# Hybrid sequence mixer: RWKV, gated delta-rule, forgetting and differential attention heads

A Trainium2 kernel in Tile, and a series of changes to it. Each change is traced through the code, then its result is given.

The kernel splits the normalized input into high and low parts, multiplies it by the input weights, and runs four kinds of mixer for each step `j`, after which the gated results go through the output projection. Each mixer is a Python generator; a small scheduler resumes them by an estimated TensorE time `pe[0]`, and names in `done` decide which code may be issued next. TensorE follows that issue order, while the other engines are scheduled by priority bands, and Tile adds the semaphores from the accesses to each tile. PSUM is handed out by `bank` as single-bank tiles under tags such as `acc`, `sc`, `cr` and `cg`. `inverses` builds triangular inverses from 32-wide blocks, and `rwkv_chain` and `gdn_chain` carry the recurrent state over the chunks.

## The inputs

The reference program's inputs, by name, type and shape:

~~~text
x: float32 [1, 512, 2048]
norm_g: float32 [1, 2048]
w_in: float32 [1, 2048, 16544]
w_out: float32 [1, 4096, 2048]
rwkv_mu: float32 [1, 3200]
rwkv_w0: float32 [1, 1024]
rwkv_w_up: float32 [1, 64, 1024]
rwkv_a0: float32 [1, 1024]
rwkv_a_up: float32 [1, 64, 1024]
rwkv_k_k: float32 [1, 1024]
rwkv_k_a: float32 [1, 1024]
rwkv_r_k: float32 [1, 16, 64]
rwkv_ln_g: float32 [1, 1024]
rwkv_ln_b: float32 [1, 1024]
fox_q_g: float32 [1, 64]
fox_k_g: float32 [1, 64]
fox_f_b: float32 [1, 16]
gdn_conv: float32 [1, 4, 3072]
gdn_a_log: float32 [1, 8]
gdn_dt_bias: float32 [1, 8]
gdn_norm_g: float32 [1, 128]
diff_q_g: float32 [1, 64]
diff_k_g: float32 [1, 64]
diff_lq1: float32 [1, 64]
diff_lk1: float32 [1, 64]
diff_lq2: float32 [1, 64]
diff_lk2: float32 [1, 64]
diff_subln_g: float32 [1, 128]
~~~

## The kernel

This version passes the check below. Parts that the changes do not touch are left out, as marked.

~~~python
import heapq
import math
from contextlib import ExitStack
import concourse.bass as bass
import concourse.tile as tile
from concourse import mybir
from concourse._compat import with_exitstack
from concourse.masks import make_identity
F32 = mybir.dt.float32
F32R = mybir.dt.float32r
BF16 = mybir.dt.bfloat16
I32 = mybir.dt.int32
AF = mybir.ActivationFunctionType
ALU = mybir.AluOpType
AX = mybir.AxisListType
PSUM = bass.MemoryType.PSUM
DRAM = bass.MemoryType.DRAM
P = 128
T = 512
NT = T // P
D = 2048
KT = D // P
G = 1024
NJ = G // P
C = 64
R_ = C + 2
EW = 2 * R_
NCH = T // C
MT = 4 * NJ
# ... lines 30 to 35 left out
BIG = 1.0e30
SLACK = 1.25
PRIO_CHAIN = 0
PRIO_W = 1_000_000
PRIO_EVAC = 2_000_000
PRIO_MIX = 4_000_000
PRIO_FILL = 6_000_000
PRIO_GEMM = 8_000_000
@with_exitstack
def hybrid_kernel(ctx: ExitStack, tc: tile.TileContext, ins, out, steps=tuple(range(NJ)), ydbg=None, tail=True):
    nc = tc.nc
    TT = nc.vector.tensor_tensor
    TS = nc.vector.tensor_scalar
    STT = nc.vector.scalar_tensor_tensor
    ACT = nc.scalar.activation
    pe = [0.0]
    def MM(o, a, b, side=1, **kw):
        n, m = math.prod(b.shape[1:]), math.prod(a.shape[1:])
        if a.dtype == F32:
            pe[0] += 4 * max(n, m, 32) / 2400 / side
        else:
            pe[0] += max(n, 256 if a.dtype == F32R else 128) / 2400 / side
        return nc.tensor.matmul(o, a, b, **kw)
    def transpose(o, a):
        pe[0] += 0.108
        return nc.tensor.transpose(o, a, ident)
    prio = {}
    def band(base):
        for b, (lo, hi) in list(prio.items()):
            if band.cur == b:
                prio[b] = (lo, tc.cur_priority)
        band.cur = base
        tc.cur_priority = prio.setdefault(base, (base, base))[1]
# ... lines 69 to 72 left out
    cp = ctx.enter_context(tc.tile_pool(name="cp", bufs=1))
    wp = ctx.enter_context(tc.tile_pool(name="wp", bufs=1))
    dr = ctx.enter_context(tc.tile_pool(name="dr", bufs=1, space=DRAM))
    pa = ctx.enter_context(tc.tile_pool(name="pa", bufs=1, space=PSUM))
# ... lines 77 to 79 left out
    def bank(tag, name, hold):
        n = len(banks[tag])
        held[name] = tag, taken[tag] % n
        banks[tag][taken[tag] % n] = pe[0] + SLACK * hold
        taken[tag] += 1
        return pa.tile([P, T], F32, name=name, tag=tag, bufs=n)
    def release(name, wait):
        tag, i = held[name]
        banks[tag][i] = pe[0] + SLACK * wait
    def free(tag, n=1):
        while True:
            b = banks[tag]
            t = max(b[(taken[tag] + i) % len(b)] for i in range(n))
            if t <= pe[0]:
                return
            yield min(t - pe[0], 1.0)
# ... lines 96 to 99 left out
    def until(*what):
        while what not in done:
            yield 0.5
    def pacc(name):
        return bank("acc", name, 0.0)
    def psc(name, hold=2.0):
        return bank("sc", name, hold)
    def ptr(name, hold=2.0):
        return bank("tr", name, hold)
    def ppo(name, hold=2.0):
        return bank("po", name, hold)
    hp_cm = tc.tile_pool(name="hp", bufs=1, side="right")
    hp = hp_cm.__enter__()
    xp_cm = tc.tile_pool(name="xp", bufs=1)
    mp = xp_cm.__enter__()
    band(PRIO_W)
    ident = cp.tile([P, P], F32, name="ident")
    make_identity(nc, ident)
    identb = cp.tile([P, P], BF16, name="identb")
    nc.vector.tensor_copy(identb, ident)
    def rsqrt_in(src, y, q, h):
        TS(y.bitcast(I32), src.bitcast(I32), 1, None, op0=ALU.logical_shift_right)
        TS(y.bitcast(I32), y.bitcast(I32), -1.0, float(0x5F3759DF), op0=ALU.mult, op1=ALU.add)
        TS(h, src, -0.5, None, op0=ALU.mult)
        for _ in range(3):
            TT(q, y, y, op=ALU.mult)
            TT(q, q, h, op=ALU.mult)
            STT(y, q, 1.5, y, op0=ALU.add, op1=ALU.mult)
    def rsqrt(pool, src, n, user, j):
        y, q, h = [pool.tile([P, n], F32, name=f"{v}_{user}{j}", tag=f"{v}_{user}", bufs=1)
                   for v in ("rsy", "rsq", "rsh")]
        rsqrt_in(src, y, q, h)
        return y
    w_in_v = w_in.rearrange("(k p) n -> p k n", p=P)
    def load_tm(wr, part, ca, cb):
        wv = wr.rearrange("p (k n) -> p k n", n=256)
        ks = slice(part * 4, part * 4 + 4)
        nc.sync.dma_start(wv[:, :, 0:P], w_in_v[:, ks, ca:ca + P])
        nc.sync.dma_start(wv[:, :, P:256], w_in_v[:, ks, cb:cb + P])
    def mm_tm(accs, t, part, wh, wl, ks=range(4), paired=False):
        o = accs[t // 2][:, (t % 2) * 256:(t % 2) * 256 + 256]
        ts_ = slice(t * P, (t + 1) * P)
        if paired:
            for k4 in ks:
                k = part * 4 + k4
                sl = slice(k4 * 256, (k4 + 1) * 256)
                MM(o, hh[:, k, ts_], wh[:, sl], start=(k == 0 and t % 2 == 0), stop=False)
                MM(o, hh[:, k, ts_], wl[:, sl], start=False, stop=False)
                MM(o, hl[:, k, ts_], wh[:, sl], start=False, stop=(k == KT - 1 and t % 2 == 1))
            return
        for k4 in ks:
            k = part * 4 + k4
            sl = slice(k4 * 256, (k4 + 1) * 256)
            MM(o, hh[:, k, ts_], wh[:, sl], start=(k == 0 and t % 2 == 0), stop=False)
            MM(o, hl[:, k, ts_], wh[:, sl], start=False, stop=False)
        for k4 in ks:
            k = part * 4 + k4
            sl = slice(k4 * 256, (k4 + 1) * 256)
            MM(o, hh[:, k, ts_], wl[:, sl], start=False, stop=(k == KT - 1 and t % 2 == 1))
    hh = hp.tile([P, KT, T], F32R, name="hh")
    hl = hp.tile([P, KT, T], F32R, name="hl")
    hp.tile([P, 120], F32, name="pad")
    xs = [mp.tile([P, D], F32, name=f"x{t}") for t in range(NT)]
    gB = mp.tile([P, D], F32, name="gB")
    w0 = []
    def load_x(t):
        n = D // 2 if t == 0 else D
        for i in range(0, D, n):
            nc.sync.dma_start(xs[t][:, i:i + n], x[t * P:(t + 1) * P, i:i + n])
    load_x(0)
    nc.sync.dma_start(gB, ins["norm_g"].to_broadcast([P, D]))
    for part in range(4):
        if part == 2:
            load_x(1)
        wr = wp.tile([P, 1024], F32, name=f"w0r{part}", tag="wr", bufs=3) if part < 2 else \
            mp.tile([P, 1024], F32, name=f"w0r{part}")
        load_tm(wr, part, FOX0 + 2 * G, DIFF0 + 2 * G)
        w0.append((wr, mp.tile([P, 1024], F32R, name=f"w0h{part}"), mp.tile([P, 1024], F32R, name=f"w0l{part}")))
# ... lines 178 to 180 left out
    ssx = mp.tile([P, NT], F32, name="ssx")
    for t in range(NT):
        band(PRIO_W)
        sq = mp.tile([P, D], F32, name=f"xsq{t}", tag="xsq", bufs=1)
# ... lines 185 to 191 left out
        st = mp.tile([P, 4], F32, name=f"xst{t}", tag="xst", bufs=1)
# ... lines 193 to 214 left out
    ones = cp.tile([P, P], F32, name="ones")
    nc.gpsimd.memset(ones, 1.0)
    tri = cp.tile([P, P], F32, name="tri")
    nc.gpsimd.affine_select(out=tri, in_=ones, pattern=[[1, P]], compare_op=ALU.is_ge,
                            fill=0.0, base=0, channel_multiplier=-1)
    sgt = cp.tile([P, P], F32, name="sgt")
    nc.gpsimd.affine_select(out=sgt, in_=ones, pattern=[[-1, P]], compare_op=ALU.is_gt,
                            fill=0.0, base=0, channel_multiplier=1)
    zb = mp.tile([P, P], BF16, name="zb")
    nc.gpsimd.memset(zb, 0.0)
    negm_q = cp.tile([P, P], BF16, name="negm_q")
    nc.gpsimd.affine_select(out=negm_q, in_=zb, pattern=[[-1, P]], compare_op=ALU.is_ge,
                            fill=-BIG, base=0, channel_multiplier=1)
    mask2 = cp.tile([P, P], F32, name="mask2")
# ... lines 229 to 234 left out
    bones = mp.tile([P, P], F32, name="bones")
# ... lines 236 to 238 left out
    bonesr = cp.tile([P, P], F32R, name="bonesr")
    nc.gpsimd.tensor_copy(bonesr, bones)
    scanm = cp.tile([P, T], BF16, name="scanm")
    nc.gpsimd.memset(scanm, 1.0)
    nc.gpsimd.memset(scanm.rearrange("p (c t) -> p c t", t=C)[:, :, 0:1], 0.0)
    al = cp.tile([P, T], F32, name="al")
    disti = mp.tile([P, T], I32, name="disti")
# ... lines 246 to 250 left out
    mp_cm = tc.tile_pool(name="mp", bufs=1)
    mp = mp_cm.__enter__()
    lcp_cm = tc.tile_pool(name="lcp", bufs=1, side="right")
    lcp = lcp_cm.__enter__()
    wcount = [0]
    WN = 1024
    def wsplit(wr, n=WN):
        wh = wp.tile([P, WN], F32R, name=f"wh{wcount[0]}", tag="wh", bufs=2)
        wcount[0] += 1
        wl = wp.tile([P, WN], F32R, name=f"wl{wcount[0]}", tag="wl", bufs=2)
        nc.scalar.copy(wh[:, 0:n], wr[:, 0:n])
        TT(wl[:, 0:n], wr[:, 0:n], wh[:, 0:n].bitcast(F32), op=ALU.subtract)
        return wh, wl
    def wtile():
        return wp.tile([P, WN], F32, name=f"wr{wcount[0]}", tag="wr", bufs=3)
# ... lines 266 to 286 left out
    def gemm_tm(ca, cb, name, evac, need, late=False):
# ... lines 288 to 291 left out
        for part, b in order:
            if part not in ws:
                band(PRIO_W)
                wr = wtile()
                load_tm(wr, part, ca, cb)
                ws[part] = wsplit(wr)
            for t in (2 * b, 2 * b + 1):
                for k4 in (0, 2):
                    band(PRIO_GEMM)
                    if accs is None:
                        accs = [pacc(f"acc_{name}_{i}") for i in range(2)]
                    mm_tm(accs, t, part, *ws[part], (k4, k4 + 1), name.startswith("fqk"))
                    yield
            if part == 3:
                yield need
                band(PRIO_EVAC)
                evac(b, accs[b])
    ydr = [dr.tile([P, T], F32, name=f"ydr{m}") for m in range(MT)]
    def put_y(m, y):
        nc.sync.dma_start(ydr[m], y)
        if ydbg is not None:
            nc.sync.dma_start(ydbg[m], y)
    def mix(acc, i, dst):
        ACT(dst, acc, AF.Copy, scale=omu[:, i:i + 1])
        STT(dst[:, 1:T], acc[:, 0:T - 1], vec("rwkv_mu", i), dst[:, 1:T], op0=ALU.mult, op1=ALU.add)
# ... lines 317 to 340 left out
    vec1 = cp.tile([P, P], F32, name="vec1")
    vec2 = cp.tile([P, P], F32, name="vec2")
    omu = cp.tile([P, 25], F32, name="omu")
    w0h = cp.tile([P, 16], F32, name="w0h")
    ka2 = cp.tile([P, 16], F32, name="ka2")
    gain = cp.tile([P, 4], F32, name="gain")
    sub8 = cp.tile([P, 1], F32, name="sub8")
    ls = cp.tile([P, 2], F32, name="ls")
    nlam = cp.tile([P, 1], F32, name="nlam")
    lor = [cp.tile([P, T], F32R, name=f"lor{i}") for i in range(2)]
    beta = cp.tile([P, NT, 8], F32, name="beta")
    gg = cp.tile([P, NT * 8], F32, name="gg")
    gcs = cp.tile([P, NT * 8], F32, name="gcs")
    gcx = cp.tile([P, 4, NT * 8], F32, name="gcx")
    cdr = dr.tile([16, T], F32, name="cdr")
    gcd = dr.tile([NT, 8, P], F32, name="gcd")
    eg = cp.tile([P, 3, NT, 8], F32, name="eg")
    eg_neg = cp.tile([P, NT, 8], F32, name="eg_neg")
    alog = cp.tile([P, 8], F32, name="alog")
    fbias = cp.tile([P, 24], F32, name="fbias")
    def vec(name, i=0):
        return vec1[:, at[name] + i:at[name] + i + 1]
    def convw(tap, n):
        return vec2[:, tap * 24 + n:tap * 24 + n + 1]
# ... lines 365 to 378 left out
    def gates_gemm():
# ... lines 380 to 384 left out
        whl = wp.tile([P, WN], F32R, name="whl", tag="wh", bufs=2)
# ... lines 386 to 397 left out
    def gates(fab0):
        fold = mp.tile([C, 32], F32, name="fold", tag="at", bufs=4)
# ... lines 400 to 403 left out
        fab = mp.tile([P, NT, 32], F32, name="fab", tag="at", bufs=4)
# ... lines 405 to 409 left out
        e1 = mp.tile([P, NT, 24], F32, name="e1", tag="at", bufs=4)
        STT(e1, fa, -1.0, fa, op0=ALU.mult, op1=ALU.min)
        ACT(e1, e1, AF.Exp)
        e2 = mp.tile([P, NT, 24], F32, name="e2", tag="at", bufs=4)
# ... lines 414 to 416 left out
        s2 = mp.tile([P, NT, 24], F32, name="s2", tag="tmp", bufs=2)
# ... lines 418 to 422 left out
        lf = mp.tile([P, NT, 24], F32, name="lf", tag="at", bufs=4)
# ... lines 424 to 430 left out
        lf_c = mp.tile([P, NT, 16], F32, name="lf_c", tag="at", bufs=4)
# ... lines 432 to 453 left out
        cf = mp.tile([P, NT, 16], F32, name="cf", tag="at", bufs=4)
# ... lines 455 to 461 left out
        gct = mp.tile([C, P], F32, name="gct", tag="at", bufs=4)
        nc.vector.tensor_copy(gct[32:64], pct[32:64, 0:P])
        nc.gpsimd.dma_start(gcd.rearrange("t h s -> (t h) s"), gct[32:64])
        ncf = mp.tile([16, T], F32, name="ncf", tag="at", bufs=4)
# ... lines 466 to 470 left out
        lq = mp.tile([P, 4, C], F32, name="lq", tag="at", bufs=4)
        for i, name in enumerate(("diff_lq1", "diff_lk1", "diff_lq2", "diff_lk2")):
            nc.gpsimd.dma_start(lq[:, i, :], ins[name].to_broadcast([P, C]))
        lprod = mp.tile([P, 2, C], F32, name="lprod", tag="at", bufs=4)
# ... lines 475 to 481 left out
    def rwkv_evac(j, i, acc):
        s = "rkv"[i]
        if s == "v":
            t = mp.tile([P, T], F32, name=f"rw_{s}{j}", tag="bon", bufs=2)
        else:
            t = lcp.tile([P, T], F32, name=f"rw_{s}{j}", tag="lc", bufs=8)
        mix(acc, 8 * i + j, t)
        return t
    def rwkv_local(j, res, st):
# ... lines 491 to 501 left out
        lw = lcp.tile([P, T], F32, name=f"lw{j}", tag="lc", bufs=8)
        ACT(lw, pw, AF.Tanh, scale=0.5, bias=w0h[:, j:j + 1])
        ta = lcp.tile([P, T], F32, name=f"ta{j}", tag="lc", bufs=8)
# ... lines 505 to 511 left out
        E1 = lcp.tile([P, NCH, C + 1], F32, name=f"E1_{j}", tag="lc", bufs=8)
        nc.gpsimd.memset(E1[:, :, 0:1], 1.0)
        ACT(E1[:, :, 1:C + 1], lwv, AF.Exp)
        Wc = mp.tile([P, NCH], F32, name=f"Wc{j}", tag="Wc", bufs=2)
        nc.gpsimd.tensor_copy(Wc, E1[:, :, C])
        E2 = lcp.tile([P, T], F32, name=f"E2_{j}", tag="lc", bufs=8)
        ACT(E2, lw, AF.Exp, scale=-1.0)
        yield 1.6
        kk = lcp.tile([P, T], F32, name=f"kk{j}", tag="lc", bufs=8)
        ACT(kk, km, AF.Copy, scale=vec("rwkv_k_k", j))
        cv = lambda t: t.rearrange("p (c t) -> p c t", t=C)
        BK = mp.tile([P, NCH, 2, C], F32, name=f"BK{j}", tag="BK", bufs=1)
        t1 = lcp.tile([P, T], F32, name=f"t1_{j}", tag="lc", bufs=8)
# ... lines 525 to 536 left out
        nr = mp.tile([P, NT, 2], F32, name=f"nr{j}", tag="nr", bufs=1)
        TS(nr, pn[:, 0:8].rearrange("p (t h) -> p t h", h=2), 1e-6, None, op0=ALU.add)
        nc.vector.reciprocal(nr, nr)
        NV = mp.tile([P, NCH, 2], F32, name=f"NV{j}", tag="NV", bufs=2)
# ... lines 541 to 545 left out
        blk = dr.tile([NB, 32, 32], F32, name=f"blk{j}", tag="blk", bufs=2)
        st.update(AR=AR, ET=ET, BKt=BKt, ZV=ZV, W=Wc, bon=vm, blk=blk)
        for q in range(2):
            yield from until("rwkv_half", j - 1, q)
            qs = slice(4 * q, 4 * q + 4)
            A_ = mp.tile([P, 4, 2, C], F32, name=f"AR{j}_{q}", tag=f"AR{q}", bufs=1)
            TT(A_[:, :, 0, :], cv(kk)[:, qs], E1[:, qs, 0:C], op=ALU.mult)
            TT(A_[:, :, 1, :], cv(rm)[:, qs], E1[:, qs, 1:C + 1], op=ALU.mult)
            yield 2.0
            yield from free("sc", 2)
            E_ = mp.tile([P, 4, 2, EW], F32, name=f"ET{j}_{q}", tag=f"ET{q}", bufs=1)
            nc.gpsimd.memset(E_[:, :, :, C:R_], 0.0)
            pse = [psc(f"pA{j}_{q}_{h}", 6.5) for h in range(2)]
            for i in range(4):
                for h in range(2):
                    hs = slice(h * C, (h + 1) * C)
                    MM(pse[h][:, i * P:(i + 1) * P], BK[hs, 4 * q + i].rearrange("p a t -> p (a t)"),
                       A_[hs, i].rearrange("p a t -> p (a t)"), start=True, stop=True)
            for i in range(4):
                for h in range(2):
                    out_ = E_[:, i, h, :].rearrange("p (a t) -> p a t", t=R_)[:, :, 0:C]
                    STT(out_, pse[h][:, i * P:(i + 1) * P].rearrange("p (a t) -> p a t", t=C),
                        NV[:, 4 * q + i, h:h + 1], mask2.rearrange("p (a t) -> p a t", t=C),
                        op0=ALU.mult, op1=ALU.mult)
            for h in range(2):
                rs = slice(32 * h, 32 * h + 32)
                b0 = 16 * h + 8 * q
                nc.gpsimd.dma_start(blk[b0:b0 + 8].rearrange("c s t -> s c t"),
                                    E_[rs, :, :, rs].rearrange("p c h t -> p (c h) t"))
            AR.append(A_)
            ET.append(E_)
            if q:
                done.add(("ET", j))
            yield 2.4
            B_ = mp.tile([P, 4, 2, C], F32, name=f"BKt{j}_{q}", tag=f"BKt{q}", bufs=1)
# ... lines 581 to 587 left out
            if q:
                done.add(("BK", j))
        yield from free("tr")
        pt = ptr(f"pV{j}", 2.5)
        for t in range(NT):
            transpose(pt[:, t * P:(t + 1) * P], vm[:, t * P:(t + 1) * P])
        ptv = pt.rearrange("p (t f) -> p t f", f=P)
        for q in range(2):
            Z_ = mp.tile([P, 4, P], F32, name=f"ZV{j}_{q}", tag=f"ZV{q}", bufs=1)
            nc.gpsimd.memset(Z_[0:C], 0.0)
            nc.scalar.copy(Z_[C:P, 0::2, :], ptv[0:C, 2 * q:2 * q + 2])
            nc.scalar.copy(Z_[C:P, 1::2, :], ptv[C:P, 2 * q:2 * q + 2])
            ZV.append(Z_)
        th = lcp.tile([P, T], F32R, name=f"th{j}", tag="lc", bufs=8)
        tl = lcp.tile([P, T], F32R, name=f"tl{j}", tag="lc", bufs=8)
        nc.scalar.copy(th, ta)
        TT(tl, ta, th.bitcast(F32), op=ALU.subtract)
        yield 2.5
        yield from free("sc")
        pb = psc(f"pb{j}", 2.2)
        MM(pb, bonesr, th, start=True, stop=False)
        MM(pb, bonesr, tl, start=False, stop=True)
        TT(vm, pb, vm, op=ALU.mult)
        done.add(("rwkv_local", j))
    def rwkv_chain(j, st, XT):
        yt = mp.tile([P, NT, P], F32, name=f"yt{j}", tag="yt", bufs=1)
        Sb = mp.tile([P, P], F32, name=f"Sb{j}", tag="Sb", bufs=1)
        nc.gpsimd.memset(Sb, 0.0)
        rs = mp.tile([P, P], F32, name=f"rs{j}", tag="rs", bufs=1)
        nc.gpsimd.memset(rs[C:P], 0.0)
        Wc = st["W"]
        for c in range(NCH):
            AR, ET, BKt, ZV = (st[n][c // 4][:, c % 4] for n in ("AR", "ET", "BKt", "ZV"))
            yield from free("cr")
            ps = bank("cr", f"pC{j}_{c}", 1.0e9)
            for h in range(2):
                hs = slice(h * C, (h + 1) * C)
                MM(ps[0:R_, P + h * C:P + (h + 1) * C], ET[:, h, 0:R_], ZV[:, hs], start=True, stop=True)
            if c:
                MM(ps[:, 0:P], AR.rearrange("p a t -> p (a t)"), Sb, start=True, stop=True)
            nc.scalar.copy(rs[0:C], ps[0:C, P:2 * P])
            yield 2.4
            y = yt[(c % 2) * C:(c % 2 + 1) * C, c // 2, :]
            if c:
                band(PRIO_CHAIN)
                TT(rs[0:C], rs[0:C], ps[0:C, 0:P], op=ALU.add)
                band(PRIO_MIX)
                nc.scalar.copy(y, ps[C:P, 0:P])
            for h in range(2):
                hs = slice(h * C, (h + 1) * C)
                MM(ps[0:R_, 2 * P + h * C:2 * P + (h + 1) * C], ET[:, h, 0:R_], rs[:, hs], start=True, stop=True)
            yield 2.0
            band(PRIO_CHAIN)
            nc.vector.tensor_copy(ZV[0:C, :], ps[0:C, 2 * P:3 * P])
            band(PRIO_MIX)
            for h in range(2):
                hs = slice(h * C, (h + 1) * C)
                MM(ps[C:P, 3 * P + h * C:3 * P + (h + 1) * C], ET[:, h, R_:R_ + C], ZV[:, hs], start=True, stop=True)
            if c < NCH - 1:
                for h in range(2):
                    hs = slice(h * C, (h + 1) * C)
                    MM(ps[hs, P:P + C], BKt[:, h], ZV[:, hs], side=2, start=True, stop=True)
            pe[0] += 0.2
            if c < NCH - 1:
                band(PRIO_CHAIN)
                W = Wc[:, c:c + 1]
                tS = mp.tile([P, C], F32, name=f"tS{j}_{c}", tag="tS", bufs=1)
                for h in range(2):
                    hs = slice(h * C, (h + 1) * C)
                    if c:
                        TS(tS[hs, :], Sb[hs, hs], W[hs, :], None, op0=ALU.mult)
                for h in range(2):
                    hs = slice(h * C, (h + 1) * C)
                    o = ps[hs, P:P + C]
                    if c:
                        STT(Sb[hs, hs], o, W[hs, :], tS[hs, :], op0=ALU.mult, op1=ALU.add)
                    else:
                        TS(Sb[hs, hs], o, W[hs, :], None, op0=ALU.mult)
                band(PRIO_MIX)
            if c:
                TT(y, y, ps[C:P, 3 * P:4 * P], op=ALU.add)
            else:
                nc.scalar.copy(y, ps[C:P, 3 * P:4 * P])
            release(f"pC{j}_{c}", 3.0)
            if c % 4 == 3:
                done.add(("rwkv_half", j, c // 4))
        yg = yt.rearrange("p t (h f) -> p (t h) f", f=C)
        mu = mp.tile([P, 8], F32, name=f"gm{j}", tag="gm", bufs=1)
        nc.vector.tensor_reduce(mu, yg, axis=AX.X, op=ALU.add)
        TS(mu, mu, 1.0 / C, None, op0=ALU.mult)
        TT(yg, yg, mu.unsqueeze(2).to_broadcast([P, 8, C]), op=ALU.subtract)
        sq = mp.tile([P, T], F32, name=f"ysq{j}", tag="tmp", bufs=2)
        ACT(sq, yt.rearrange("p t f -> p (t f)"), AF.Square)
        nc.vector.tensor_reduce(mu, sq.rearrange("p (g f) -> p g f", f=C), axis=AX.X, op=ALU.add)
        TS(mu, mu, 1.0 / C, 64e-5, op0=ALU.mult, op1=ALU.add)
# ... lines 683 to 690 left out
        y = mp.tile([P, T], F32, name=f"yr{j}", tag="tmp", bufs=2)
# ... lines 692 to 695 left out
    def gdn_evac(j, i, acc):
        s = "qkv"[i]
        n = 8 * i + j
        if s == "v":
            a = mp.tile([P, T], F32, name=f"gc_{s}{j}", tag="gc_v", bufs=1)
        else:
            a = mp.tile([P, T], F32, name=f"gc_{s}{j}", tag=f"gc_{s}", bufs=1)
        ACT(a, acc, AF.Copy, scale=convw(3, n))
        for d in (1, 2, 3):
            STT(a[:, d:T], acc[:, 0:T - d], convw(3 - d, n), a[:, d:T], op0=ALU.mult, op1=ALU.add)
        return a
    def gdn_silu(j, s, a):
        t = mp.tile([P, T], F32, name=f"gt_{s}{j}", tag="tmp", bufs=2)
        ACT(t, a, AF.Tanh, scale=0.5)
        STT(a, t, 1.0, a, op0=ALU.add, op1=ALU.mult)
    def gdn_sums(j, s, pt):
        sq = mp.tile([P, T], F32, name=f"gsq{s}{j}", tag="tmp", bufs=2)
        ss = mp.tile([P, NT], F32, name=f"gss{s}{j}", tag="gss", bufs=2)
        ACT(sq, pt, AF.Square)
        nc.vector.tensor_reduce(ss, sq.rearrange("p (t f) -> p t f", f=P), axis=AX.X, op=ALU.add)
        TS(ss, ss, 4e-6, None, op0=ALU.add)
        return ss
    def gdn_transposed(j, s, a):
        pt = ptr(f"pg{s}{j}", 3.0)
        for t in range(NT):
            transpose(pt[:, t * P:(t + 1) * P], a[:, t * P:(t + 1) * P])
        return pt
    def gdn_local(j, res):
        yield from until("gdn_chain", j - 1)
        GA = mp.tile([P, NT, 2, P], F32, name=f"GA{j}", tag="GA", bufs=1)
# ... lines 726 to 745 left out
        KTs = mp.tile([P, NT, P], F32, name=f"KTs{j}", tag="KTs", bufs=1)
# ... lines 747 to 749 left out
        sc = mp.tile([P, 4, NT], F32, name=f"gsc{j}", tag="gsc", bufs=2)
# ... lines 751 to 761 left out
        vn = mp.tile([P, NT, P], F32, name=f"vn{j}", tag="vn", bufs=1)
# ... lines 763 to 780 left out
    def gdn_norms(j, q2, cq):
        yield from free("tr")
        rq = rsqrt(mp, gdn_sums(j, "q", gdn_transposed(j, "q", q2)), 4, "gq", j)
        TS(cq, rq, P ** -0.5, None, op0=ALU.mult)
    def gdn_chain(j, st, XG):
        q2, k2, KTs, vn, GA, cq = (st[n] for n in ("q2", "k2", "KTs", "vn", "GA", "cq"))
        ot = vn
        S = mp.tile([P, P], F32, name=f"Sg{j}", tag="Sg", bufs=1)
        for c in range(NT):
            cs = slice(c * P, (c + 1) * P)
            yield from free("cg")
            ps = bank("cg", f"pG{j}_{c}", 1.0e9)
            if c:
                MM(ps[:, 0:P], k2[:, cs], S, start=True, stop=True)
                MM(ps[:, P:2 * P], q2[:, cs], S, start=True, stop=True)
                rs = mp.tile([P, P], F32, name=f"grs{j}_{c}", tag="gs", bufs=4)
                band(PRIO_CHAIN)
                STT(rs, ps[:, 0:P], eg_neg[:, c, j:j + 1], vn[:, c, :], op0=ALU.mult, op1=ALU.add)
                band(PRIO_MIX)
                ACT(ot[:, c, :], ps[:, P:2 * P], AF.Copy, scale=eg[:, 0, c, j:j + 1])
            else:
                rs = vn[:, 0, :]
            yield 2.4
            MM(ps[:, 2 * P:3 * P], XG[:, c, :], rs, start=True, stop=True)
            Y = mp.tile([P, P], F32, name=f"gY{j}_{c}", tag="gs", bufs=4)
            band(PRIO_CHAIN)
            nc.scalar.copy(Y, ps[:, 2 * P:3 * P])
            band(PRIO_MIX)
            yield 2.4
            if c < NT - 1:
                MM(ps[:, 0:P], KTs[:, c, :], Y, start=True, stop=True)
            MM(ps[:, 3 * P:4 * P], GA[:, c, 1, :], Y, start=True, stop=True)
            band(PRIO_CHAIN)
            if c < NT - 1:
                if c:
                    STT(S, S, eg[:, 2, c, j:j + 1], ps[:, 0:P], op0=ALU.mult, op1=ALU.add)
                else:
                    nc.vector.tensor_copy(S, ps[:, 0:P])
            if c:
                TT(ot[:, c, :], ot[:, c, :], ps[:, 3 * P:4 * P], op=ALU.subtract)
            else:
                TS(ot[:, c, :], ps[:, 3 * P:4 * P], -1.0, None, op0=ALU.mult)
            band(PRIO_MIX)
            release(f"pG{j}_{c}", 3.2)
        done.add(("gdn_chain", j))
        sq = mp.tile([P, T], F32, name=f"osq{j}", tag="tmp", bufs=2)
        ACT(sq, ot.rearrange("p t f -> p (t f)"), AF.Square)
        so = mp.tile([P, NT], F32, name=f"gso{j}", tag="gso", bufs=2)
        nc.vector.tensor_reduce(so, sq.rearrange("p (t f) -> p t f", f=P), axis=AX.X, op=ALU.add)
# ... lines 830 to 842 left out
        y = mp.tile([P, T], F32, name=f"yg{j}", tag="tmp", bufs=2)
# ... lines 844 to 846 left out
    NB = 48
    def inverses(j, ET, GA, blk, start_rwkv):
# ... lines 849 to 852 left out
        A = mp.tile([112, 32, 32], F32, name=f"bA{j}", tag="BK", bufs=1)
# ... lines 854 to 858 left out
        X = lcp.tile([112, 16, 32], F32, name=f"bX{j}", tag="lc", bufs=8)
# ... lines 860 to 863 left out
        pr = lcp.tile([112, 512], F32, name=f"bP{j}", tag="lc", bufs=8)
# ... lines 865 to 872 left out
        xb = dr.tile([NB, 16, 2, 32], F32, name=f"xb{j}", tag="xb", bufs=2)
# ... lines 874 to 878 left out
        XT = [t[0:C, :, 0:C] for t in ETf]
        for q in range(2):
            for h in range(2):
                rs = slice(32 * h, 32 * h + 32)
                b0 = 16 * h + 8 * q
                nc.gpsimd.dma_start(XT[q][rs, :, rs], xb[b0:b0 + 8].rearrange("c s t -> s c t"))
        XG = GA[:, :, 0, :]
        for q in range(4):
            rs = slice(32 * q, 32 * q + 32)
            nc.gpsimd.dma_start(XG[rs, :, rs], xb[32 + 4 * q:36 + 4 * q].rearrange("c s t -> s c t"))
        XQ = mp.tile([P, 4, 32], F32, name=f"XQ{j}", tag="gs", bufs=4)
        for g in range(4):
            nc.gpsimd.dma_start(XQ[32 * g:32 * g + 32], xb[16 + g:32:4].rearrange("m s t -> s m t"))
        yield 14.5
        yield from until("rwkv_local", j)
        XN = lcp.tile([P, 16, 32], F32, name=f"XN{j}", tag="lc", bufs=8)
        for q in range(2):
            nc.vector.transpose(XN[0:32, 8 * q:8 * q + 8], XT[q][0:32, :, 0:32])
        XNg = mp.tile([P, 4, 32], F32, name=f"XNg{j}", tag="gs", bufs=4)
        for b in range(2):
            rs = slice(64 * b, 64 * b + 32)
            nc.vector.transpose(XNg[rs], XG[rs, :, rs])
        yield 2.0
        yield from free("sc", 2)
        pg, pg3 = [psc(f"pm{n}{j}", 1.0e9) for n in "rg"]
        Q = [slice(32 * g, 32 * g + 32) for g in range(4)]
        for n in range(4):
            for g in range(4):
                m = 4 * n + g
                MM(pg[Q[g], 32 * n:32 * n + 32], ETf[m // 8][0:32, m % 8, 32:64], XN[0:32, m, :], side=4,
                   start=True, stop=True)
        for c in range(NT):
            for b in (0, 2):
                MM(pg3[Q[b + 1], 32 * c:32 * c + 32], GA[Q[b], c, 0, Q[b + 1]], XNg[Q[b], c, :], side=2,
                   start=True, stop=True)
        Gs = mp.tile([P, 4, 32], F32, name=f"Gs{j}", tag="gs", bufs=4)
        nc.scalar.copy(Gs.rearrange("p c t -> p (c t)"), pg[:, 0:128])
        Gg = mp.tile([P, NT, 32], F32, name=f"Gg{j}", tag="gs", bufs=4)
        for b in (0, 2):
            nc.scalar.copy(Gg[Q[b + 1]].rearrange("p c t -> p (c t)"), pg3[Q[b + 1], 0:128])
        XL = lcp.tile([C, NT, C], F32, name=f"XL{j}", tag="lc", bufs=8)
        nc.gpsimd.memset(XL[0:32, :, 32:64], 0.0)
        nc.vector.tensor_copy(XL[0:32, :, 0:32], XNg[0:32])
        for c in range(NT):
            nc.vector.transpose(XL[32:64, c, 32:64], XG[32:64, c, 32:64])
        yield 2.0
        for n in range(4):
            for g in range(4):
                MM(pg[Q[g], 128 + 32 * n:160 + 32 * n], Gs[Q[g], n, :], XQ[Q[g], n, :], side=4, start=True, stop=True)
        for c in range(NT):
            for b in (0, 2):
                MM(pg3[Q[b], 128 + 32 * c:160 + 32 * c], Gg[Q[b + 1], c, :], XG[Q[b + 1], c, Q[b + 1]], side=2,
                   start=True, stop=True)
            MM(pg3[32:64, 256 + 32 * c:288 + 32 * c], XG[32:64, c, 32:64], Gg[32:64, c, :], start=True, stop=True)
        for q in range(2):
            for g in range(4):
                nc.scalar.copy(XT[q][0:32, g::4, 32:64],
                               pg[Q[g], 128 + 64 * q:192 + 64 * q].rearrange("p (c t) -> p c t", t=32))
        start_rwkv(XT)
        for b in (0, 2):
            nc.scalar.copy(XG[Q[b], :, Q[b + 1]], pg3[Q[b], 128:256].rearrange("p (c t) -> p c t", t=32))
        nc.scalar.copy(XL[32:64, :, 0:32], pg3[32:64, 256:384].rearrange("p (c t) -> p c t", t=32))
        release(f"pmr{j}", 4.0)
        release(f"pmg{j}", 4.0)
        yield 3.0
        yield from free("sc")
        pg4 = psc(f"pm4{j}", 1.0e9)
        for c in range(NT):
            MM(pg4[64:128, 64 * c:64 * c + 64], GA[0:64, c, 0, 64:128], XL[:, c, :], start=True, stop=True)
        yield 0.8
        G2 = lcp.tile([P, NT, C], F32, name=f"G2{j}", tag="lc", bufs=8)
        nc.scalar.copy(G2[64:128].rearrange("p c t -> p (c t)"), pg4[64:128, 0:256])
        for c in range(NT):
            MM(pg4[0:64, 256 + 64 * c:320 + 64 * c], G2[64:128, c, :], XG[64:128, c, 64:128], start=True, stop=True)
# ... lines 953 to 955 left out
    def qk_evac(j, kind):
        tiles = []
        def evac(b, acc):
            if b == 0:
                tiles.extend(mp.tile([P, NT, P], F32, name=f"{s}a{kind}{j}", tag="qa", bufs=2) for s in "qk")
                tiles.append(mp.tile([P, 16], F32, name=f"ss{kind}{j}", tag="ss", bufs=2))
            qa, ka, ss = tiles
            av = acc.rearrange("p (t s f) -> p t s f", t=2, s=2)
            sq = mp.tile([P, T], F32, name=f"sq{kind}{j}_{b}", tag="tmp", bufs=2)
            ACT(sq, acc, AF.Square)
            for s, dst in enumerate((qa, ka)):
                nc.scalar.copy(dst[:, 2 * b:2 * b + 2, :], av[:, :, s])
            nc.vector.tensor_reduce(ss[:, 8 * b:8 * b + 8], sq.rearrange("p (g f) -> p g f", f=C),
                                    axis=AX.X, op=ALU.add)
        return tiles, evac
    def qk_heads(j, ev, kind):
# ... lines 972 to 982 left out
        for s, src in enumerate((qa, ka)):
            big, small = [mp.tile([P, T], F32R, name=f"{'QK'[s]}{n}{kind}{j}", tag=f"{'QK'[s]}{n}", bufs=1)
# ... lines 985 to 997 left out
    def scores(qk, qi, name, biases, masked):
# ... lines 999 to 1009 left out
        for h in range(2):
# ... lines 1011 to 1013 left out
            mx = mp.tile([P, 1], F32, name=f"mx{name}_{h}", tag="mx", bufs=4)
            pr = mp.tile([P, T], F32, name=f"pr{name}_{h}", tag="at", bufs=4)
            sm = mp.tile([P, 1], F32, name=f"sm{name}_{h}", tag="sm", bufs=4)
# ... lines 1017 to 1021 left out
    def transposed(pr, qi, name):
        yield from free("tr")
        pt = ptr(f"pP{name}")
        for kt in range(qi + 1):
            transpose(pt[:, kt * P:(kt + 1) * P], pr[:, kt * P:(kt + 1) * P])
        kv = (qi + 1) * P
        nc.scalar.copy(pr[:, 0:kv], pt[:, 0:kv])
        yield 1.8
    def blocks(scored, weighted):
        cur = yield from scored(0)
        yield 3.5
        for qi in range(NT):
            nxt = (yield from scored(qi + 1)) if qi < NT - 1 else None
            yield 2.0 if nxt else 3.5
            yield from weighted(qi, cur)
            cur = nxt
    def fox(j, ev, values, nb):
# ... lines 1039 to 1041 left out
        V = values[0][:, :, 0:P]
        yield from free("po")
        po = ppo(f"po{j}", 1.0e9)
        def scored(qi):
            kv = (qi + 1) * P
            res = yield from scores(qk, qi, f"f{j}_{qi}", [nb[:, h, 0:kv] for h in range(2)], False)
            for pr, sm in res:
                nc.vector.reciprocal(sm, sm)
                TS(pr[:, 0:kv], pr[:, 0:kv], sm, None, op0=ALU.mult)
            return res
        def weighted(qi, res):
            for h, (pr, _) in enumerate(res):
                yield from transposed(pr, qi, f"f{j}_{qi}_{h}")
            for kt in range(qi + 1):
                for h, (pr, _) in enumerate(res):
                    MM(po[h * C:(h + 1) * C, qi * P:(qi + 1) * P], V[:, kt, h * C:(h + 1) * C],
                       pr[:, kt * P:(kt + 1) * P], side=2, start=(kt == 0), stop=(kt == qi))
            pe[0] += 0.2
        yield from blocks(scored, weighted)
        y = mp.tile([P, T], F32, name=f"yf{j}", tag="at", bufs=4)
# ... lines 1062 to 1065 left out
    def diff(j, ev, V):
# ... lines 1067 to 1071 left out
        s0 = mp.tile([P, NT], F32, name=f"s0_{j}", tag="s0", bufs=2)
        def scored(qi):
            kv = (qi + 1) * P
            (p0, sm0), (p1, sm1) = yield from scores(qk, qi, f"d{j}_{qi}", [al[:, T - kv:T]] * 2, True)
            nc.vector.reciprocal(sm1, sm1)
            nc.vector.reciprocal(s0[:, qi:qi + 1], sm0)
            STT(sm1, sm1, nlam, sm0, op0=ALU.mult, op1=ALU.mult)
            STT(p0[:, 0:kv], p1[:, 0:kv], sm1, p0[:, 0:kv], op0=ALU.mult, op1=ALU.add)
            return p0
        def weighted(qi, p0):
            yield from transposed(p0, qi, f"d{j}_{qi}")
            for kt in range(qi + 1):
                MM(po[:, qi * P:(qi + 1) * P], p0[:, kt * P:(kt + 1) * P], V[:, kt, :],
                   start=(kt == 0), stop=(kt == qi))
        yield from blocks(scored, weighted)
        done.add(("values", j))
        sq = mp.tile([P, T], F32, name=f"dsq{j}", tag="at", bufs=4)
        ACT(sq, po, AF.Square)
        od = mp.tile([P, NT, P], F32, name=f"od{j}", tag="at", bufs=4)
        nc.scalar.copy(od.rearrange("p t f -> p (t f)"), po)
        release(f"pd{j}", 2.5)
        so = mp.tile([P, NT], F32, name=f"dso{j}", tag="dso", bufs=2)
# ... lines 1094 to 1106 left out
        y = mp.tile([P, T], F32, name=f"yd{j}", tag="at", bufs=4)
# ... lines 1108 to 1112 left out
    def spawn(wait, gen):
        count[0] += 1
        heapq.heappush(threads, (pe[0] + SLACK * wait, count[0], gen))
    def gdn(j, res, local):
        yield from until("gates")
        gst = yield from gdn_local(j, res)
        done.add(("gdn_local", j))
        spawn(4.0, gdn_norms(j, gst["q2"], gst["cq"]))
        yield 1.5
        yield from until("ET", j)
        XG = yield from inverses(j, local["ET"], gst["GA"], local["blk"],
                                 lambda XT: spawn(1.5, rwkv_chain(j, local, XT)))
        done.add(("inverses", j))
        spawn(1.0, gdn_chain(j, gst, XG))
    def v_evac(V):
        def evac(b, acc):
            nc.scalar.copy(V[:, 2 * b:2 * b + 2, :].rearrange("p t f -> p (t f)"), acc)
        return evac
    first = [g * NJ + j for j in range(NJ // 2) for g in range(4)]
    gdr = {m: dr.tile([P, T], F32, name=f"gdr{m}") for m in first}
    early = first[:2] if tail else []
    second = [g * NJ + j for j in range(NJ // 2, NJ) for g in range(4)]
    def silu2(th, acc):
        ACT(th, acc, AF.Tanh, scale=0.5)
        STT(th, th, 1.0, acc, op0=ALU.add, op1=ALU.mult)
    def gated(pool, m, acc, tags, bufs):
        band(PRIO_EVAC)
        yv = pool.tile([P, T], F32, name=f"zy{m}", tag=tags[0], bufs=bufs)
        nc.scalar.dma_start(yv, ydr[m])
        th = pool.tile([P, T], F32, name=f"zt{m}", tag=tags[1], bufs=bufs)
        silu2(th, acc)
        STT(yv, th, 0.5, yv, op0=ALU.mult, op1=ALU.mult)
        return yv
    def new_v(j):
        return mp.tile([P, NT, 256], F32, name=f"V{j}", tag="V", bufs=1)
    def main():
# ... lines 1149 to 1151 left out
        lo = mp.tile([P, T], F32, name="lo", tag="tmp", bufs=2)
# ... lines 1153 to 1160 left out
        fab0 = mp.tile([C, T], F32, name="fab0", tag="tmp", bufs=2)
        nc.vector.tensor_copy(fab0, acc[0:C, :])
        spawn(1.0, gates(fab0))
        for j in steps:
            rres, gres = {}, {}
            band(PRIO_MIX)
            up = mp.tile([P, 2, P], F32, name=f"up{j}", tag="up", bufs=1)
            uh = mp.tile([P, 2, P], F32R, name=f"uh{j}", tag="uh", bufs=1)
            ul = mp.tile([P, P], F32R, name=f"ul{j}", tag="ul", bufs=1)
# ... lines 1170 to 1196 left out
            nb = mp.tile([P, 2, T], F32, name=f"nb{j}", tag="nb", bufs=1)
# ... lines 1198 to 1202 left out
            if j == 0:
                V = V0
                for m in early:
                    acc = yield from gemm_fm(Z0 + m * P, f"z{m}")
                    band(PRIO_EVAC)
                    g = mp.tile([P, T], F32, name=f"zt{m}", tag="tmp", bufs=2)
                    silu2(g, acc)
                    nc.scalar.dma_start(gdr[m], g)
            else:
                V = new_v(j)
# ... lines 1213 to 1231 left out
    with tc.manual_schedule(engines={nc.tensor.engine}):
        while stream is not None or threads:
            wait = stream is None or (need is not None and need not in done)
            if threads and (wait or threads[0][0] <= pe[0]):
                at_, _, gen = heapq.heappop(threads)
                pe[0] = max(pe[0], at_)
# ... lines 1238 to 1252 left out
    zp_cm = tc.tile_pool(name="zp", bufs=1, side="right")
    zp = zp_cm.__enter__()
    op_a = ctx.enter_context(tc.tile_pool(name="op_a", bufs=1))
    gh, gl = {}, {}
    def run(gen):
        while True:
            try:
                next(gen)
            except StopIteration as e:
                return e.value
    for m in second:
        acc = run(gemm_fm(Z0 + m * P, f"z{m}"))
        g = gated(zp, m, acc, ("zy", "zt"), 3)
        gh[m] = op_a.tile([P, T], F32R, name=f"gh{m}")
        gl[m] = op_a.tile([P, T], F32R, name=f"gl{m}")
# ... lines 1268 to 1271 left out
    op_b = ctx.enter_context(tc.tile_pool(name="op_b", bufs=1, side="right"))
    band(PRIO_MIX)
    for m in first:
        gh[m] = op_b.tile([P, T], F32R, name=f"gh{m}")
        gl[m] = op_b.tile([P, T], F32R, name=f"gl{m}")
        gr = op_b.tile([P, T], F32, name=f"gr{m}", tag="gr", bufs=4)
        nc.gpsimd.dma_start(gr, gdr[m])
        if m in early:
            yv = op_b.tile([P, T], F32, name=f"yv{m}", tag="gr", bufs=4)
            nc.gpsimd.dma_start(yv, ydr[m])
            STT(gr, gr, 0.5, yv, op0=ALU.mult, op1=ALU.mult)
        nc.scalar.copy(gh[m], gr)
        TT(gl[m], gr, gh[m].bitcast(F32), op=ALU.subtract)
    op_b.tile([P, 120], F32, name="pad2")
# ... lines 1286 to 1288 left out
    halves = (range(NJ // 2, NJ), range(NJ // 2))
    sets = ("acc", "acc", "sc", "sc"), ("tr", "po", "cr", "cg")
    for nb in range(D // T):
        cs = slice(nb * T, (nb + 1) * T)
        accs = [bank(tag, f"acc_o{nb}_{t}", 0.0) for t, tag in enumerate(sets[nb % 2])]
        for half in range(2):
            for q in halves[half]:
# ... lines 1296 to 1313 left out
        for t in range(NT):
            band(PRIO_EVAC)
            xo = op_a.tile([P, T], F32, name=f"xo{nb}_{t}", tag="xo", bufs=6)
# ... lines 1317 to 1319 left out
_INS = ['x', 'norm_g', 'w_in', 'w_out', 'rwkv_mu', 'rwkv_w0', 'rwkv_w_up', 'rwkv_a0', 'rwkv_a_up', 'rwkv_k_k',
# ... lines 1321 to 1323 left out
def kernel(**inputs):
# ... lines 1325 to 1331 left out
    for name in _INS:
        a = _np.ascontiguousarray(inputs[name])
        arrays[f"in_{name}"] = a
        aps[name] = nc.dram_tensor(f"in_{name}", a.shape, _mybir.dt.from_np(a.dtype), kind="ExternalInput").ap()
    o = nc.dram_tensor("out_0", inputs["x"].shape, F32, kind="ExternalOutput").ap()
# ... lines 1337 to 1341 left out
~~~

## The check

Each version is built for the chip and then run in the instruction-level simulator with its race detector on. The run must end, and the outputs must be finite and agree with the reference within bounds. A version can fail by a data race (a PSUM bank conflict among them), a semaphore race, a deadlock, NaN or inf, wrong values, a read of memory that it has not written, or a refusal by the build. The simulator fills memory that was never written with NaN and refuses most reads of bytes that still belong to an earlier tile. Tile gives a tile its slot at its first write; tiles of one tag take their slots in the order in which the code first writes them, while other ready work may be reordered; a deadlock over slots is found when the kernel is built.

## Change 1, to the kernel above

~~~diff
--- before.py
+++ after.py
@@ -797,7 +797,6 @@
                 band(PRIO_CHAIN)
                 STT(rs, ps[:, 0:P], eg_neg[:, c, j:j + 1], vn[:, c, :], op0=ALU.mult, op1=ALU.add)
                 band(PRIO_MIX)
-                ACT(ot[:, c, :], ps[:, P:2 * P], AF.Copy, scale=eg[:, 0, c, j:j + 1])
             else:
                 rs = vn[:, 0, :]
             yield 2.4
@@ -810,18 +809,19 @@
             if c < NT - 1:
                 MM(ps[:, 0:P], KTs[:, c, :], Y, start=True, stop=True)
             MM(ps[:, 3 * P:4 * P], GA[:, c, 1, :], Y, start=True, stop=True)
-            band(PRIO_CHAIN)
             if c < NT - 1:
+                band(PRIO_CHAIN)
                 if c:
                     STT(S, S, eg[:, 2, c, j:j + 1], ps[:, 0:P], op0=ALU.mult, op1=ALU.add)
                 else:
                     nc.vector.tensor_copy(S, ps[:, 0:P])
+                band(PRIO_MIX)
             if c:
+                ACT(ot[:, c, :], ps[:, P:2 * P], AF.Copy, scale=eg[:, 0, c, j:j + 1])
                 TT(ot[:, c, :], ot[:, c, :], ps[:, 3 * P:4 * P], op=ALU.subtract)
             else:
                 TS(ot[:, c, :], ps[:, 3 * P:4 * P], -1.0, None, op0=ALU.mult)
-            band(PRIO_MIX)
-            release(f"pG{j}_{c}", 3.2)
+            release(f"pG{j}_{c}", 5.0)
         done.add(("gdn_chain", j))
         sq = mp.tile([P, T], F32, name=f"osq{j}", tag="tmp", bufs=2)
         ACT(sq, ot.rearrange("p t f -> p (t f)"), AF.Square)
@@ -924,12 +924,12 @@
         yield 2.0
         for n in range(4):
             for g in range(4):
-                MM(pg[Q[g], 128 + 32 * n:160 + 32 * n], Gs[Q[g], n, :], XQ[Q[g], n, :], side=4, start=True, stop=True)
+                MM(pg[Q[g], 256 + 32 * n:288 + 32 * n], Gs[Q[g], n, :], XQ[Q[g], n, :], side=4, start=True, stop=True)
         for c in range(NT):
             for b in (0, 2):
-                MM(pg3[Q[b], 128 + 32 * c:160 + 32 * c], Gg[Q[b + 1], c, :], XG[Q[b + 1], c, Q[b + 1]], side=2,
+                MM(pg[Q[b], 384 + 32 * c:416 + 32 * c], Gg[Q[b + 1], c, :], XG[Q[b + 1], c, Q[b + 1]], side=2,
                    start=True, stop=True)
-            MM(pg3[32:64, 256 + 32 * c:288 + 32 * c], XG[32:64, c, 32:64], Gg[32:64, c, :], start=True, stop=True)
+            MM(pg[32:64, 32 * c:32 * c + 32], XG[32:64, c, 32:64], Gg[32:64, c, :], start=True, stop=True)
         for q in range(2):
             for g in range(4):
                 nc.scalar.copy(XT[q][0:32, g::4, 32:64],
~~~

The change moves the scaled copy of `ps[:, P:2 * P]` into `ot` in `gdn_chain` after the `Y` matmuls, and gives the second-round matmuls of `inverses` new target columns, all in `pg`. Two things are to be checked: whether `ps[:, P:2 * P]` keeps its product until the moved `ACT`, and whether the copies into `XT`, `XG` and `XL` read the columns those matmuls write.

For `c` above 0, the `q2` matmul writes columns 128 to 255 of `ps`. The later matmuls write columns 256 to 383 (`XG`), 0 to 127 (`KTs`) and 384 to 511 (`GA`). The Trainium skill's PSUM page says that a first matmul clears written-bits, not data, so the moved `ACT` still finds its product.

In `inverses`, `pg3` now receives only the first-round products, in columns 0 to 127 of partitions 32-63 and 96-127. The copies still read `pg3[Q[b], 128:256]` into `XG` and `pg3[32:64, 256:384]` into `XL`. No matmul of this tile writes those columns, so the reads meet bytes of an earlier `sc` tile.

`pg` holds two more faults. The `XT` copies read its unwritten columns 128 to 255, and the matmuls with operands `Gs[Q[0]]` and `Gg[Q[1]]`, in different row tiles, both write its partitions 0-31 and nothing orders them. Both come with or after the second-round matmuls, issued after `yield 2.0`, while of all the matmuls the reads of `pg3` need only its first-round ones, so they can come first. On a chip, stale sums would enter the inverses.

Verdict: it reads memory that it has not written, or goes out of bounds.

Result: the version read memory that it had not written, or went out of bounds.

~~~text
RuntimeError: Attempt to read data for psum tensor pmg0_2469 (id: 74) accessed memory that's potentially conflicting with
  - pSf0_3_1_2316 (line 85, id: 67)
~~~

## Change 2, to the kernel above

~~~diff
--- before.py
+++ after.py
@@ -797,7 +797,6 @@
                 band(PRIO_CHAIN)
                 STT(rs, ps[:, 0:P], eg_neg[:, c, j:j + 1], vn[:, c, :], op0=ALU.mult, op1=ALU.add)
                 band(PRIO_MIX)
-                ACT(ot[:, c, :], ps[:, P:2 * P], AF.Copy, scale=eg[:, 0, c, j:j + 1])
             else:
                 rs = vn[:, 0, :]
             yield 2.4
@@ -810,18 +809,19 @@
             if c < NT - 1:
                 MM(ps[:, 0:P], KTs[:, c, :], Y, start=True, stop=True)
             MM(ps[:, 3 * P:4 * P], GA[:, c, 1, :], Y, start=True, stop=True)
-            band(PRIO_CHAIN)
             if c < NT - 1:
+                band(PRIO_CHAIN)
                 if c:
                     STT(S, S, eg[:, 2, c, j:j + 1], ps[:, 0:P], op0=ALU.mult, op1=ALU.add)
                 else:
                     nc.vector.tensor_copy(S, ps[:, 0:P])
+                band(PRIO_MIX)
             if c:
+                ACT(ot[:, c, :], ps[:, P:2 * P], AF.Copy, scale=eg[:, 0, c, j:j + 1])
                 TT(ot[:, c, :], ot[:, c, :], ps[:, 3 * P:4 * P], op=ALU.subtract)
             else:
                 TS(ot[:, c, :], ps[:, 3 * P:4 * P], -1.0, None, op0=ALU.mult)
-            band(PRIO_MIX)
-            release(f"pG{j}_{c}", 3.2)
+            release(f"pG{j}_{c}", 5.0)
         done.add(("gdn_chain", j))
         sq = mp.tile([P, T], F32, name=f"osq{j}", tag="tmp", bufs=2)
         ACT(sq, ot.rearrange("p t f -> p (t f)"), AF.Square)
@@ -909,7 +909,7 @@
                    start=True, stop=True)
         for c in range(NT):
             for b in (0, 2):
-                MM(pg3[Q[b + 1], 32 * c:32 * c + 32], GA[Q[b], c, 0, Q[b + 1]], XNg[Q[b], c, :], side=2,
+                MM(pg[Q[b + 1], 128 + 32 * c:160 + 32 * c], GA[Q[b], c, 0, Q[b + 1]], XNg[Q[b], c, :], side=2,
                    start=True, stop=True)
         Gs = mp.tile([P, 4, 32], F32, name=f"Gs{j}", tag="gs", bufs=4)
         nc.scalar.copy(Gs.rearrange("p c t -> p (c t)"), pg[:, 0:128])
~~~

The change moves the scaled copy into `ot` in `gdn_chain` after the `Y` matmuls, and sends the first-round `GA` by `XNg` products in `inverses` to columns of `pg`. Two things are to be checked: whether the copies into `Gg` read the region where those products are written, and whether `vn[:, c, :]` is read into `rs` before the moved `ACT` overwrites it through `ot`.

The copies into `Gg` read `pg3[Q[b + 1], 0:128]`, while the `GA` by `XNg` products now land in columns 128 to 255 of `pg`. Those copies therefore read columns that nothing has written, which is one fault.

In `gdn_chain`, `STT` reads `vn[:, c, :]` into `rs`; `rs` feeds `Y`, and `Y` feeds the `GA` matmul into the bank that the moved `ACT` reads. Tile serializes the accesses of different engines to a bank of one tile, so `vn` is read before it is overwritten.

On TensorE, the sixteenth matmul (`n` = 3, `g` = 3) has operands on partitions 0-31 and writes `pg[Q[3], 96:128]`. Two matmuls later, `c` = 0 and `b` = 2 takes operands from partitions 64-95 and writes `pg[Q[3], 128:160]`. No wait on the earlier matmul, and no copy of its result, stands between them. The Trainium skill's PSUM page says that different row tiles of one tiling mode writing one bank and quadrant raise a collision. This is met before the `Gg` copies: `Gg` shares tag `gs` with `Gs`, whose first write comes earlier and waits for the matmuls into `pg`.

Verdict: it fails with a data race.

Result: the version failed with a data race.

~~~text
PsumBankConflict: PSUM bank conflict (core 0): PE WRITE(pmr0_2468) and the earlier PE WRITE(pmr0_2468) both use PSUM bank 2, partitions 96-127, and nothing orders them: the earlier instruction is PE instruction #1348 and engine PE is only synchronized with PE instructions through #1313. PSUM collision: two Tensor Engine matmuls from different row tiles (stationary operands at SBUF partitions 0 and 64, tiling mode 32x32) write the same PSUM bank quadrant (partitions 96-127 and 96-127) without ordering. The PE array runs different row tiles of one tiling mode concurrently; on trn2 this is NRT error 1004 (PSUM_COLLISION) at 4 or more fp32 columns per matmul and silently wrong sums at 1-2 columns. Order the two with a semaphore wait, or put them on different banks. (neuron-cc's scheduler fences such pairs, in a pass concourse does not run; Tile serializes the accesses to each PSUM bank.)
[cut]
~~~

## Change 3, to the kernel above

~~~diff
--- before.py
+++ after.py
@@ -797,7 +797,6 @@
                 band(PRIO_CHAIN)
                 STT(rs, ps[:, 0:P], eg_neg[:, c, j:j + 1], vn[:, c, :], op0=ALU.mult, op1=ALU.add)
                 band(PRIO_MIX)
-                ACT(ot[:, c, :], ps[:, P:2 * P], AF.Copy, scale=eg[:, 0, c, j:j + 1])
             else:
                 rs = vn[:, 0, :]
             yield 2.4
@@ -810,18 +809,19 @@
             if c < NT - 1:
                 MM(ps[:, 0:P], KTs[:, c, :], Y, start=True, stop=True)
             MM(ps[:, 3 * P:4 * P], GA[:, c, 1, :], Y, start=True, stop=True)
-            band(PRIO_CHAIN)
             if c < NT - 1:
+                band(PRIO_CHAIN)
                 if c:
                     STT(S, S, eg[:, 2, c, j:j + 1], ps[:, 0:P], op0=ALU.mult, op1=ALU.add)
                 else:
                     nc.vector.tensor_copy(S, ps[:, 0:P])
+                band(PRIO_MIX)
             if c:
+                ACT(ot[:, c, :], ps[:, P:2 * P], AF.Copy, scale=eg[:, 0, c, j:j + 1])
                 TT(ot[:, c, :], ot[:, c, :], ps[:, 3 * P:4 * P], op=ALU.subtract)
             else:
                 TS(ot[:, c, :], ps[:, 3 * P:4 * P], -1.0, None, op0=ALU.mult)
-            band(PRIO_MIX)
-            release(f"pG{j}_{c}", 3.2)
+            release(f"pG{j}_{c}", 3.0)
         done.add(("gdn_chain", j))
         sq = mp.tile([P, T], F32, name=f"osq{j}", tag="tmp", bufs=2)
         ACT(sq, ot.rearrange("p t f -> p (t f)"), AF.Square)
@@ -886,9 +886,6 @@
         for q in range(4):
             rs = slice(32 * q, 32 * q + 32)
             nc.gpsimd.dma_start(XG[rs, :, rs], xb[32 + 4 * q:36 + 4 * q].rearrange("c s t -> s c t"))
-        XQ = mp.tile([P, 4, 32], F32, name=f"XQ{j}", tag="gs", bufs=4)
-        for g in range(4):
-            nc.gpsimd.dma_start(XQ[32 * g:32 * g + 32], xb[16 + g:32:4].rearrange("m s t -> s m t"))
         yield 14.5
         yield from until("rwkv_local", j)
         XN = lcp.tile([P, 16, 32], F32, name=f"XN{j}", tag="lc", bufs=8)
@@ -899,48 +896,49 @@
             rs = slice(64 * b, 64 * b + 32)
             nc.vector.transpose(XNg[rs], XG[rs, :, rs])
         yield 2.0
-        yield from free("sc", 2)
-        pg, pg3 = [psc(f"pm{n}{j}", 1.0e9) for n in "rg"]
-        Q = [slice(32 * g, 32 * g + 32) for g in range(4)]
-        for n in range(4):
-            for g in range(4):
-                m = 4 * n + g
-                MM(pg[Q[g], 32 * n:32 * n + 32], ETf[m // 8][0:32, m % 8, 32:64], XN[0:32, m, :], side=4,
-                   start=True, stop=True)
+        yield from free("sc")
+        pg = psc(f"pm{j}", 4.0)
+        for m in range(16):
+            MM(pg[32:64, 32 * m:32 * m + 32], ETf[m // 8][0:32, m % 8, 32:64], XN[0:32, m, :], start=True, stop=True)
+        Gs = lcp.tile([P, 16, 32], F32, name=f"Gs{j}", tag="lc", bufs=8)
+        nc.scalar.copy(Gs[32:64].rearrange("p c t -> p (c t)"), pg[32:64, :])
+        yield 1.2
+        yield from free("sc")
+        pg2 = psc(f"pm2{j}", 4.0)
+        for m in range(16):
+            MM(pg2[0:32, 32 * m:32 * m + 32], Gs[32:64, m, :], XT[m // 8][32:64, m % 8, 32:64], start=True, stop=True)
+        for q in range(2):
+            nc.scalar.copy(XT[q][0:32, :, 32:64],
+                           pg2[0:32, 256 * q:256 * q + 256].rearrange("p (c t) -> p c t", t=32))
+        start_rwkv(XT)
+        yield 1.5
+        yield from free("sc")
+        pg3 = psc(f"pm3{j}", 1.0e9)
         for c in range(NT):
-            for b in (0, 2):
-                MM(pg3[Q[b + 1], 32 * c:32 * c + 32], GA[Q[b], c, 0, Q[b + 1]], XNg[Q[b], c, :], side=2,
-                   start=True, stop=True)
-        Gs = mp.tile([P, 4, 32], F32, name=f"Gs{j}", tag="gs", bufs=4)
-        nc.scalar.copy(Gs.rearrange("p c t -> p (c t)"), pg[:, 0:128])
+            for b in range(2):
+                lo_, hi_ = slice(64 * b, 64 * b + 32), slice(64 * b + 32, 64 * b + 64)
+                MM(pg3[hi_, 32 * c:32 * c + 32], GA[lo_, c, 0, hi_], XNg[lo_, c, :], start=True, stop=True)
         Gg = mp.tile([P, NT, 32], F32, name=f"Gg{j}", tag="gs", bufs=4)
-        for b in (0, 2):
-            nc.scalar.copy(Gg[Q[b + 1]].rearrange("p c t -> p (c t)"), pg3[Q[b + 1], 0:128])
+        for b in range(2):
+            hi_ = slice(64 * b + 32, 64 * b + 64)
+            nc.scalar.copy(Gg[hi_].rearrange("p c t -> p (c t)"), pg3[hi_, 0:P])
+        yield 1.0
         XL = lcp.tile([C, NT, C], F32, name=f"XL{j}", tag="lc", bufs=8)
         nc.gpsimd.memset(XL[0:32, :, 32:64], 0.0)
         nc.vector.tensor_copy(XL[0:32, :, 0:32], XNg[0:32])
         for c in range(NT):
             nc.vector.transpose(XL[32:64, c, 32:64], XG[32:64, c, 32:64])
-        yield 2.0
-        for n in range(4):
-            for g in range(4):
-                MM(pg[Q[g], 128 + 32 * n:160 + 32 * n], Gs[Q[g], n, :], XQ[Q[g], n, :], side=4, start=True, stop=True)
         for c in range(NT):
-            for b in (0, 2):
-                MM(pg3[Q[b], 128 + 32 * c:160 + 32 * c], Gg[Q[b + 1], c, :], XG[Q[b + 1], c, Q[b + 1]], side=2,
-                   start=True, stop=True)
+            for b in range(2):
+                lo_, hi_ = slice(64 * b, 64 * b + 32), slice(64 * b + 32, 64 * b + 64)
+                MM(pg3[lo_, 128 + 32 * c:160 + 32 * c], Gg[hi_, c, :], XG[hi_, c, hi_], start=True, stop=True)
             MM(pg3[32:64, 256 + 32 * c:288 + 32 * c], XG[32:64, c, 32:64], Gg[32:64, c, :], start=True, stop=True)
-        for q in range(2):
-            for g in range(4):
-                nc.scalar.copy(XT[q][0:32, g::4, 32:64],
-                               pg[Q[g], 128 + 64 * q:192 + 64 * q].rearrange("p (c t) -> p c t", t=32))
-        start_rwkv(XT)
-        for b in (0, 2):
-            nc.scalar.copy(XG[Q[b], :, Q[b + 1]], pg3[Q[b], 128:256].rearrange("p (c t) -> p c t", t=32))
+        for b in range(2):
+            lo_, hi_ = slice(64 * b, 64 * b + 32), slice(64 * b + 32, 64 * b + 64)
+            nc.scalar.copy(XG[lo_, :, hi_], pg3[lo_, 128:256].rearrange("p (c t) -> p c t", t=32))
         nc.scalar.copy(XL[32:64, :, 0:32], pg3[32:64, 256:384].rearrange("p (c t) -> p c t", t=32))
-        release(f"pmr{j}", 4.0)
-        release(f"pmg{j}", 4.0)
-        yield 3.0
+        release(f"pm3{j}", 2.0)
+        yield 1.5
         yield from free("sc")
         pg4 = psc(f"pm4{j}", 1.0e9)
         for c in range(NT):
@@ -1282,7 +1280,6 @@
             STT(gr, gr, 0.5, yv, op0=ALU.mult, op1=ALU.mult)
         nc.scalar.copy(gh[m], gr)
         TT(gl[m], gr, gh[m].bitcast(F32), op=ALU.subtract)
-    op_b.tile([P, 120], F32, name="pad2")
     w_out_v = w_out.rearrange("(g j p) n -> p g j n", p=P, g=4)
     x_v = x.rearrange("(t p) n -> p t n", p=P)
     out_v = out[0].rearrange("(t p) n -> p t n", p=P)
~~~

The change delays the scaled copy into `ot` in `gdn_chain`, and rewrites the merges in `inverses` to use `pg`, `pg2` and `pg3` in turn, without `XQ` and with `Gs` under tag `lc`. Two things are to be checked: whether the eight `lc` slots suffice with `Gs` among them, and whether each merge matmul reads operands on matching partitions that earlier instructions have written.

`XN`, `Gs`, `XL` and `G2` take `lc` slots in this part of `inverses`. `XN` is last read by the sixteen matmuls into `pg`, whose output the copy into `Gs` reads. `Gs` is last read by the sixteen matmuls into `pg2`, issued before `XL` is first written. `XL` is last read, in the printed lines, by the matmuls into `pg4` whose output the copy into `G2` reads, so these four need one slot at a time. A next `rwkv_local`, held at `yield from until("inverses", j - 1)`, still uses `rm`, `km`, `lw` and `ta`. That makes five of eight slots, and the 512 floats of `Gs` fit beside the 520 of `E1`.

Matmuls into `pg` take `ETf` and `XN` on partitions 0-31; transposes wrote `XN`. Those into `pg2` take `Gs[32:64]`, copied from `pg[32:64, :]`, and the `XT` block on 32-63, filled by DMA from `xb`.

For `pg3`, `lo_` starts at 0 or 64 and `hi_` at 32 or 96. Transposes write `XNg[lo_, c, :]`, copies write `Gg[hi_]`, and DMA writes `XG[hi_, c, hi_]`. The copies out read columns 128 to 383 exactly where the second group wrote. Every operand pair matches and is written first. The two rounds into `pg3` write its partitions 32-63 from different row tiles, but the copies into `Gg` stand between them. In `gdn_chain` no matmul after the `q2` one names columns 128 to 255 of `ps`, so the delayed `ACT` still reads its product.

Verdict: it passes the check.

Result: the version passed the check.

## Change 4, to the kernel above

~~~diff
--- before.py
+++ after.py
@@ -797,7 +797,6 @@
                 band(PRIO_CHAIN)
                 STT(rs, ps[:, 0:P], eg_neg[:, c, j:j + 1], vn[:, c, :], op0=ALU.mult, op1=ALU.add)
                 band(PRIO_MIX)
-                ACT(ot[:, c, :], ps[:, P:2 * P], AF.Copy, scale=eg[:, 0, c, j:j + 1])
             else:
                 rs = vn[:, 0, :]
             yield 2.4
@@ -810,18 +809,19 @@
             if c < NT - 1:
                 MM(ps[:, 0:P], KTs[:, c, :], Y, start=True, stop=True)
             MM(ps[:, 3 * P:4 * P], GA[:, c, 1, :], Y, start=True, stop=True)
-            band(PRIO_CHAIN)
             if c < NT - 1:
+                band(PRIO_CHAIN)
                 if c:
                     STT(S, S, eg[:, 2, c, j:j + 1], ps[:, 0:P], op0=ALU.mult, op1=ALU.add)
                 else:
                     nc.vector.tensor_copy(S, ps[:, 0:P])
+                band(PRIO_MIX)
             if c:
+                ACT(ot[:, c, :], ps[:, P:2 * P], AF.Copy, scale=eg[:, 0, c, j:j + 1])
                 TT(ot[:, c, :], ot[:, c, :], ps[:, 3 * P:4 * P], op=ALU.subtract)
             else:
                 TS(ot[:, c, :], ps[:, 3 * P:4 * P], -1.0, None, op0=ALU.mult)
-            band(PRIO_MIX)
-            release(f"pG{j}_{c}", 3.2)
+            release(f"pG{j}_{c}", 5.0)
         done.add(("gdn_chain", j))
         sq = mp.tile([P, T], F32, name=f"osq{j}", tag="tmp", bufs=2)
         ACT(sq, ot.rearrange("p t f -> p (t f)"), AF.Square)
~~~

The change moves the scaled copy of `ps[:, P:2 * P]` into `ot` in `gdn_chain` after the `Y` matmuls, narrows the `PRIO_CHAIN` band and lengthens the release estimate. Two things are to be checked: whether `ps[:, P:2 * P]` stays intact through the later `start=True` matmuls into `ps`, and whether `vn[:, c, :]`, which `ot` aliases, is read into `rs` before the moved `ACT` overwrites it.

For `c` above 0, `MM(ps[:, P:2 * P], q2[:, cs], S, start=True, stop=True)` fills columns 128 to 255. Three matmuls follow: `XG` into columns 256 to 383, `KTs` into 0 to 127 when `c < NT - 1`, and `GA` into 384 to 511. None of them names columns 128 to 255, and `start=True` clears written-bits without touching stored words. So the product is intact when the moved `ACT` reads it.

`ot = vn` makes both names one tile. `STT` reads `vn[:, c, :]` and writes `rs`; the `XG` matmul reads `rs`, the copy into `Y` reads that result, and the `GA` matmul reads `Y`. The `ACT` follows `GA` in the same bank, and Tile serializes those accesses, so the whole chain lies before its write to `ot[:, c, :]`. The `TT` after it reads the value just written. For `c` = 0 there is no `ACT`, and `TS` writes `ot[:, 0, :]` from a product derived from `vn[:, 0, :]`.

The band and release figures alter priorities and time estimates, which can shift the issue order but remove no dependency that Tile tracks.

Verdict: it passes the check.

Result: the version passed the check.
